# A change to a kernel

A Trainium2 kernel in raw Bass. Each change is traced through the code before it is run; then its result is given, and at the end why.

## The inputs

From the reference program:

~~~python
D_MODEL = 1024
BATCH = 1
SEQ = 512
DEPTH = 2
DEC_BATCH = 8
DEC_SEQ = 8
PAST_LEN = 256
PAGE_SIZE = 128
N_MIXERS = 2
N_A_LAYERS = (DEPTH + 1) // 2
N_B_LAYERS = DEPTH // 2
A_HEADS = 8
A_KDIM = 128
A_VDIM = 256
A_QK_WIDTH = A_HEADS * A_KDIM
A_V_WIDTH = A_HEADS * A_VDIM
A_CHUNK = 32
B_GROUPS = ((128, 1), (512, 4), (2048, 16))
B_HEADS_PER_GROUP = 4
B_HEAD_DIM = 128
B_N_HEADS = len(B_GROUPS) * B_HEADS_PER_GROUP
B_WIDTH = B_N_HEADS * B_HEAD_DIM
B_QBLOCK = 128
ROPE_THETA = 10000.0
EPS = 1e-6
kernel_name = 'hgrn2_dilated_swa_adaln_decode_step'
_drawn_inputs = setup_inputs
def setup_inputs(seed: int = 0) -> dict:
    key = jax.random.key(seed)
    ks = jax.random.split(key, 24)
    nrm = jax.random.normal
    f32 = jnp.float32
    Hg, hd = B_HEADS_PER_GROUP, B_HEAD_DIM
    return {
        'x_prompt': nrm(ks[0], (BATCH, SEQ, D_MODEL), f32),
        'x_sample': nrm(ks[1], (DEC_BATCH, DEC_SEQ, D_MODEL), f32),
        'state_hgrn': 0.5 * nrm(ks[2], (N_A_LAYERS, DEC_BATCH, A_HEADS, A_KDIM, A_VDIM), f32),
        'cache_kv_w128': nrm(ks[3], (N_B_LAYERS, DEC_BATCH, min(128, PAST_LEN), 2, Hg, hd), f32),
        'cache_kv_w512': nrm(ks[4], (N_B_LAYERS, DEC_BATCH, min(512, PAST_LEN), 2, Hg, hd), f32),
        'cache_kv_w2048': nrm(ks[5], (N_B_LAYERS, DEC_BATCH, min(2048, PAST_LEN), 2, Hg, hd), f32),
        'c_prompt': nrm(ks[6], (BATCH, D_MODEL), f32),
        'c_sample': nrm(ks[7], (DEC_BATCH, D_MODEL), f32),
        'norm_w': 1.0 + 0.01 * nrm(ks[8], (DEPTH, D_MODEL), f32),
        'ada_w': 0.5 * D_MODEL ** -0.5 * nrm(ks[9], (DEPTH, D_MODEL, 3 * D_MODEL), f32),
        'ada_b': 0.01 * nrm(ks[10], (DEPTH, 3 * D_MODEL), f32),
        'a_lower_bounds': 0.1 * nrm(ks[11], (DEPTH, A_QK_WIDTH), f32),
        'a_w_in': D_MODEL ** -0.5 * nrm(ks[12], (N_A_LAYERS, D_MODEL, 2 * A_QK_WIDTH + 2 * A_V_WIDTH), f32),
        'a_b_f': 0.1 * nrm(ks[13], (N_A_LAYERS, A_QK_WIDTH), f32),
        'a_g_norm_w': 1.0 + 0.01 * nrm(ks[14], (N_A_LAYERS, A_VDIM), f32),
        'a_w_out': A_V_WIDTH ** -0.5 * nrm(ks[15], (N_A_LAYERS, A_V_WIDTH, D_MODEL), f32),
        'b_w_in': D_MODEL ** -0.5 * nrm(ks[16], (N_B_LAYERS, D_MODEL, 4 * B_WIDTH), f32),
        'b_q_norm_w': 1.0 + 0.01 * nrm(ks[17], (N_B_LAYERS, B_HEAD_DIM), f32),
        'b_k_norm_w': 1.0 + 0.01 * nrm(ks[18], (N_B_LAYERS, B_HEAD_DIM), f32),
        'b_w_out': B_WIDTH ** -0.5 * nrm(ks[19], (N_B_LAYERS, B_WIDTH, D_MODEL), f32),
    }
def setup_inputs(seed=0):
    import zlib
    import numpy as np
    out = dict(_drawn_inputs(seed))
    spreads = {}
    factors = {'cache_kv_w128': 5.913,
     'cache_kv_w512': 8.0,
     'cache_kv_w2048': 8.0,
     'norm_w': 5.781,
     'a_g_norm_w': 8.0,
     'b_q_norm_w': 8.0,
     'b_k_norm_w': 8.0,
     'a_b_f': 3.167}
    for name, (base, spread) in spreads.items():
        noise = np.random.default_rng([zlib.crc32(name.encode()), seed]).standard_normal(out[name].shape)
        drawn = base * np.exp(spread * noise) if base else spread * noise
        out[name] = __import__('jax').numpy.asarray(drawn.astype(out[name].dtype))
    for name, factor in factors.items():
        out[name] = (out[name] * factor).astype(out[name].dtype)
    return out
~~~

## The kernel

This version passes the check below. Parts that the changes do not touch are left out, as marked.

~~~python
from contextlib import ExitStack
import numpy as np
import concourse.bass as bass
from concourse import mybir
F32 = mybir.dt.float32
F32R = mybir.dt.float32r
U8 = mybir.dt.uint8
ALU = mybir.AluOpType
ACT = mybir.ActivationFunctionType
AX_X = mybir.AxisListType.X
P = 128
D = 1024
KD = D // P
TP = 512
DB, DS = 8, 8
TS = DB * DS
T = TP + TS
# ... lines 18 to 25 left out
CH = TP // P
LEVELS = (1, 2, 4, 8, 16, 32, 64)
MASKED = 5
BL = 32
NB = CH + 1
XS = 8
BH, BHD = 12, 128
# ... lines 33 to 46 left out
def constants():
# ... lines 48 to 62 left out
    half = BHD // 2
    inv = (np.float32(THETA) ** (-np.arange(half, dtype=np.float32) / np.float32(half))).astype(np.float32)
# ... lines 65 to 67 left out
    time = 16 * i + 4 * q
# ... lines 69 to 99 left out
def program(nc, I, O):
    with ExitStack() as ctx:
# ... lines 102 to 115 left out
        ident = sb("ident", [P, P])
# ... lines 117 to 131 left out
        X = ctx.enter_context(nc.psum_tensor("X", [P, 4, 512], F32))
# ... lines 133 to 168 left out
        v0_t, v0_done = sem("v0_t"), sem("v0_done")
# ... lines 170 to 176 left out
        ss_ready, ss_mask, ss_max, ss_exp = sem("ss_ready"), sem("ss_mask"), sem("ss_max"), sem("ss_exp")
# ... lines 178 to 180 left out
        parked1, unparked1, y_t, y_read = (sem(x) for x in "parked1 unparked1 y_t y_read".split())
        y_out = [sem("y_out0"), sem("y_out1")]
# ... lines 183 to 188 left out
        zeros_done = sem("zeros_done")
# ... lines 190 to 192 left out
        def cols(w, k0, nk, c0, width):
            return w[k0 * P:(k0 + nk) * P, c0:c0 + width].rearrange("(k p) c -> p k c", p=P)
        def piece(key, w, k0, nk, c0, width, freed):
            stream.append((key, cols(w, k0, nk, c0, width), nk, width, freed))
        aw, ow, adaw = I["a_w_in"][0], I["a_w_out"][0], I["ada_w"]
        count = {"split": 0, "used": 0}
        def split_piece(key, w, k0, nk, c0, width, ticket):
            count["split"] += 1
            split_no[key] = (count["split"] - 1, ticket)
            piece(key, w, k0, nk, c0, width, (raw_split, count["split"]))
        def used_piece(key, w, k0, nk, c0, width):
            count["used"] += 1
            piece(key, w, k0, nk, c0, width, (raw_used, count["used"]))
# ... lines 206 to 230 left out
        def pair_piece(key, k0, c0, c1, ticket):
# ... lines 232 to 234 left out
            src = w[:, k0:k0 + 4, c0 // P:c1 // P + 1:(c1 - c0) // P, :]
# ... lines 236 to 272 left out
        def split_hi(key):
# ... lines 274 to 284 left out
            act.activation(w_hi[:, i % SPLITS, 0:size], raw[:, n % RAWS, 0:size], ACT.Copy).then_inc(hi_done, 1)
# ... lines 286 to 314 left out
        def row_passes(tile, k, wh, wl):
            rows = slice(tile * P, tile * P + P)
            if tile == CH:
                return ((h_hi[:, k, rows], wh), (h_hi[:, k, rows], wl))
            return ((h_hi[:, k, rows], wh), (h_lo[:, k, rows], wh), (h_hi[:, k, rows], wl))
# ... lines 320 to 333 left out
        def low_half(n, src, dst):
            nc.scalar.activation(dst, src[TS:P], ACT.Copy).then_inc(low_out, 1)
# ... lines 336 to 341 left out
        def project_ada(n, bank):
# ... lines 343 to 345 left out
            for k in range(KD):
                q = k % 4 * 32
                last = nc.tensor.matmul(PJ[q:q + 32, bank, n % 4 * P:n % 4 * P + P], scT[:, k, :], w[:, k, :],
# ... lines 349 to 362 left out
        def turn_ada(rows, c, out):
            nc.tensor.wait_ge(adr_done, c + 1)
            for q in range(4):
                last = nc.tensor.matmul(out[:, q, :], rows[:, q * P:(q + 1) * P], fold[:], start=True, stop=True)
            last.then_inc(adt_done, 1)
        def turn_ada_groups(c):
            nc.tensor.wait_ge(adr_done, c + 1)
            nc.tensor.wait_ge(ada_done, c)
            for q in range(4):
                last = nc.tensor.transpose(ada_banks[c // 11][:, q * P:(q + 1) * P], adr[:, q * P:(q + 1) * P], ident[:])
# ... lines 373 to 400 left out
        def second_norm_act(act, chain):
# ... lines 402 to 411 left out
            act.activation(h_hi[:, :, TP:T], xa[:, :, TP:T], ACT.Copy).then_inc(n_hx, 1)
# ... lines 413 to 458 left out
        def first_pe(pe):
            pe.wait_ge(s_x[0], 32)
            for k in range(KD):
# ... lines 462 to 465 left out
                rows, seqs = x_turned(k)
                for t in range(CH):
                    pe.transpose(rows[:, t * P:(t + 1) * P], x_row[:, t, k * P:(k + 1) * P], ident[:])
                pe.transpose(seqs, x_row[0:TS, CH, k * P:(k + 1) * P], ident[0:TS, 0:TS]).then_inc(x_t, 1)
                if k == 3:
                    pe.wait_ge(par_in, 16 * len(PARAMS))
                    pe.transpose(X[:, 2, 0:NPAR], par_rows, ident[0:NPAR, 0:NPAR]).then_inc(par_t, 1)
# ... lines 473 to 512 left out
        def first_act(act, chain):
# ... lines 514 to 528 left out
            copy = lambda out, src: act.activation(out, src, ACT.Copy)
            for k in range(KD):
# ... lines 531 to 535 left out
                act.activation(h_hi[:, k, 0:T], oz[:, k, :], ACT.Copy).then_inc(n_hx, 1)
# ... lines 537 to 539 left out
        def first_dve(dve, chain):
# ... lines 541 to 546 left out
            def amplitudes(half):
                k0, k1 = 4 * half, 4 * half + 4
                dve.wait_ge(adt_done, 2 * half + 2)
                read_ada(0, k0, k1, ada_t0[:, k0:k1])
                read_ada(0, KD + k0, KD + k1, ada_t0[:, KD + k0:KD + k1])
                dve.wait_ge(ada_done, 2 * half + 2)
                make_amp(0, k0, k1)
                dve.wait_ge(amp_done, half + 1)
# ... lines 555 to 558 left out
            for k in range(KD):
                dve.wait_ge(x_t, k + 1)
                rows, seqs = x_turned(k)
                dve.tensor_copy(xT[:, k, 0:TP], rows)
# ... lines 563 to 632 left out
        at = sb("at", [P, CH, P], stack=st)
# ... lines 634 to 679 left out
        def act_step(act, chain, h):
# ... lines 681 to 720 left out
            if new:
# ... lines 722 to 733 left out
                act.activation(v_[:, b, 0:CH, :].rearrange("p c v -> p (c v)"),
                               PJ[:, 0:2, :].rearrange("p e n -> p (e n)"), ACT.Copy).then_inc(pj_read[0], 1)
            if scan:
                act.wait_ge(kt_ready, g + 1)
                act.activation(kr[:].rearrange("p c k -> p (c k)"), X[:, 3, :], ACT.Copy).then_inc(kr_done, 1)
                act.wait_ge(orow_ready, g + 1)
                act.activation(orow[:], X[:, 2, 0:ADV], ACT.Copy).then_inc(orow_done, 1)
# ... lines 741 to 743 left out
                act.activation(os_[:], X[:, 2, 384:512].rearrange("p (j t) -> p j t", j=2), ACT.Copy).then_inc(os_done, 1)
            if new:
                level_exps(5 if scan else 6, XS)
            if new:
# ... lines 748 to 752 left out
                act.activation(adr[:], PJ[:, 3, :], ACT.Copy).then_inc(adr_done, 1)
# ... lines 754 to 769 left out
        def dve_gram(dve, chain, g, group):
# ... lines 771 to 782 left out
            else:
                if g >= 1:
                    dve.wait_ge(op_ready, g)
                for q in range(4):
                    r = slice(BL * q, BL * q + BL)
# ... lines 788 to 793 left out
        def dve_sub(dve, h, i):
# ... lines 795 to 798 left out
            if i < 7:
                L = LEVELS[i]
# ... lines 801 to 809 left out
        def dve_step(dve, chain, h):
# ... lines 811 to 906 left out
            def new_states(b0, ready, bank, read):
                dve.wait_ge(ready, g + 1)
                for i in range(4):
                    n = b0 + i % 2 + i // 2 * 4
                    ins = dve.scalar_tensor_tensor(out=s0[:, gb, n], in0=s0[:, gb, n],
                                                   scalar=dl[:, gb, CH + n:CH + n + 1],
                                                   in1=X[:, bank + i // 2, i % 2 * ADV:(i % 2 + 1) * ADV],
# ... lines 914 to 937 left out
        def level_blocks(i):
            L = LEVELS[i - 1]
            return tuple((x, x + L, x + L, x + 2 * L) for x in range(0, P, 2 * L))
        def wide_at(i):
            L, c0 = LEVELS[i - 1], (i - 6) * CH * BL
            return X[:, 2, c0:c0 + CH * L].rearrange("p (c t) -> p c t", c=CH)
# ... lines 944 to 967 left out
        def pe_states(pe, g):
# ... lines 969 to 971 left out
            for c in range(CH):
                pe.transpose(X[:, 3, c * P:(c + 1) * P], kh[:, c * P:(c + 1) * P], ident[:])
            pe.transpose(X[0:TS, 1, 0:P], kh[:, TP:T], ident[:]).then_inc(kt_ready, 1)
# ... lines 975 to 977 left out
            for x in range(2):
                r = slice(BL * x, BL * x + BL)
# ... lines 980 to 999 left out
        def pe_new_states(pe, g, b0, bank, ready):
            for i in range(2):
                for x in range(2):
                    r = slice(32 * x, 32 * x + 32)
                    last = pe.matmul(X[:, bank + x, i * ADV:(i + 1) * ADV], kz[r, b0 + i], v_[r, g % 2, CH],
                                     start=True, stop=True)
            last.then_inc(ready, 1)
        def pe_mean(pe, f):
# ... lines 1008 to 1013 left out
            for bank, a, z in ((0, 0, TP), (1, TP, T)):
                for j in range(1 if halved else 2):
                    last = pe.matmul(X[:, bank, 0:z - a], ones[:], sq0[:, j, a:z], start=(j == 0), stop=(halved or j == 1))
# ... lines 1017 to 1105 left out
        def oz_hi(n0, n1):
            act = nc.scalar
            act.wait_ge(pj_ready, OUT0)
            for n in range(n0, n1):
                act.wait_ge(fin_done, n + 1)
                act.activation(o_hi(n), oz[:, n, :], ACT.Copy).then_inc(oh_done, 1)
# ... lines 1112 to 1127 left out
        def in_tail(*shape):
            n = int(np.prod(shape))
            ap = tail[:, tail_at[0]:tail_at[0] + n]
            tail_at[0] += n
            assert tail_at[0] <= (2 * AH - BH) * T
            names = "abcd"[:len(shape)]
            return ap.rearrange(f"p ({' '.join(names)}) -> p {' '.join(names)}", **dict(zip(names, shape))) \
                if len(shape) > 1 else ap
        tcos = sb("tcos", [P, CH + 1, 2, BHD], stack=st2)
        tsin = sb("tsin", [P, CH + 1, 2, BHD], stack=st2)
        ra = sb("ra", [P, 2 * 2 * BHD], stack=st2)
        sq_ = sb("sq_", [P, 2 * 2 * BHD], mybir.dt.bfloat16, stack=st2)
        rb = sb("rb", [P, 2 * 2 * BHD], stack=st2)
        rows = sb("rows", [P, 2, CH + 1, 2, BHD], stack=st2)
        qkT = sb("qkT", [P, 3, 2, T], stack=st2)
        vr = sb("vr", [P, 3, CH + 1, BHD], stack=st2)
        p0_all = sb("p0", [P, CH * TP], stack=st2)
        p0 = p0_all[:, 0:2 * TP].rearrange("p (t k) -> p t k", t=CH)
        swaps = p0_all[:, 3 * TP:3 * TP + 2 * P + 8]
        p12 = sb("p12", [P, 2, CH, P], stack=st2)
        pt = sb("pt", [P, CH, TP], stack=st2)
        kvc = sb("kvc", [P, KVS, DB, BHD], stack=st2)
        kcT = sb("kcT", [P, DB, P], stack=st2)
# ... lines 1151 to 1157 stand in the diff
        prow = in_tail(3, P)
        m0 = in_tail(2 * P // 4).bitcast(U8)
        stats = in_tail(2, 3, CH)
        nm, sm = stats[:, 0], stats[:, 1]
        nat = in_tail(2, CH)
        to_rows, to_nat = swaps[:, 0:P], swaps[:, P:2 * P]
        of_r, of_t = swaps[:, 2 * P:2 * P + 4], swaps[:, 2 * P + 4:2 * P + 8]
        swap_z, swap_t, cx0 = in_tail(8 * CH), in_tail(8 * CH), in_tail(CH)
        wx, cx = (in_tail(3, CH) for _ in range(2))
        mn, den = in_tail(CH), in_tail(CH)
        nms, sms, wxs, cxs = (in_tail(3) for _ in range(4))
        mns, dens = in_tail(1), in_tail(1)
        ssum, rr = in_tail(2, 4), in_tail(2, 4)
        seq_sum = in_tail(2 * P)[0:TS]
        st2.close()
        xa = kvc[:].rearrange("p s b c -> p (s b c)")[:, 0:KD * T].rearrange("p (k t) -> p k t", k=KD)
# ... lines 1174 to 1180 stand in the diff
        masks = ((m0, masks_raw[:, 0:n0], I["c_mask0"]),
                 (m12[:].rearrange("p g k -> p (g k)"), masks_raw[:, n0:n0 + n12], I["c_mask12"]),
                 (ms_, masks_raw[0:TS, n0 + n12:n0 + n12 + MS], I["c_masks"]))
        xpark1 = nc.dram_tensor("xpark1", (P, KD * T), F32, kind="Internal").ap()
        st3 = ExitStack()
        xT2 = sb("xT2", [P, KD, T], stack=st3)
        yg2 = sb("yg2", [P, 2, TS], stack=st3)
        yr = sb("yr", [P, 2, CH + 1, P], stack=st3)
        st3.close()
        SCALE = BHD ** -0.5
        CACHES = ("cache_kv_w128", "cache_kv_w512", "cache_kv_w512", "cache_kv_w2048")
        TILE_AT = (0, TP - 320, TP - 192, TP)
        SEG = (0, 192, 512, MS)
        GROUP_OF = (0, 1, 1, 2)
        kv_total, kv_count = [], [0] * KVS
        def kv_tile(j, i):
            return (8 * j + i) % KVS
        def kv_load(sp, j, i):
            m, n, side = 8 * j + i, i % 4, i // 4
            if m == 0:
                sp.wait_ge(n_hx, 2 * KD + 1)
# ... lines 1202 to 1226 left out
        def store_k(sp, j, g):
            w = 3 * j + g
            sp.wait_ge(rows_done, 3 * w + 3)
            store_rows(sp, 0, g, j, rows[:, w % 2, :, 1, :], k_out[w % 2])
        def store_v(sp, j):
            sp.wait_ge(v0_done, j + 1)
            sp.wait_ge(pj_read[1], (ticket_a(j, 7)) // 2 + 1)
            sp.dma_start(O["kv128_prompt"][0, 0, :, 1, j, :], vr[:, 0, CH - 1, :]).then_inc(v_out, 16)
            sp.dma_start(O["kv128_sample"][0, :, :, 1, j, :].rearrange("b t c -> (b t) c"), vr[0:TS, 0, CH, :]).then_inc(v_out, 16)
            for g in (1, 2):
                store_rows(sp, 1, g, j, vr[:, g], v_out)
        after = {}
# ... lines 1239 to 1254 left out
        def chunk_in(j, g, c):
            t0, n, p, bank = chunk(c)
# ... lines 1257 to 1260 left out
            else:
                out = PJ[:, bank, :].rearrange("p (t f) -> p t f", t=2)
# ... lines 1263 to 1265 left out
        def rope_act(act, chain, j, g, c):
            t0, n, p, bank = chunk(c)
# ... lines 1268 to 1289 left out
        def rope_dve(dve, chain, j, g, c):
            t0, n, p, bank = chunk(c)
# ... lines 1292 to 1305 left out
            dst = rows[0:p, w % 2, t0:t0 + n]
# ... lines 1307 to 1313 left out
        def rope_pool(pool, j, g, c):
            t0, n, p, bank = chunk(c)
# ... lines 1316 to 1327 left out
            out = rows[0:p, (3 * j + g) % 2, t0:t0 + n].rearrange("p t s c -> p (t s c)")
# ... lines 1329 to 1366 left out
                        last.then_inc(tiles_ready, 1)
            last.then_inc(pj_ready, 1)
            pe.wait_ge(n_hx, 2 * KD + 1)
            pe.wait_ge(n_lo, 2 * KD + 1)
            for k in range(KD):
                last = product(X[:, 2, 0:256], CH, k)
                if k == 3:
                    last.then_inc(half_used, 1)
            last.then_inc(pj_ready, 1)
        def pe_rows_23s(pe, j, t):
            begin(ticket_a(j, t))
            begin(ticket_a(j, t + 1))
            for kk in range(2):
                rows_k(pe, j, t, 2, kk, kk == 0)
            for tile in (3, 4):
                last = rows_k(pe, j, t, tile, 0, True)
            last.then_inc(half_used, 1)
            for tile in (3, 4):
                rows_k(pe, j, t, tile, 1, False).then_inc(pj_ready, 1)
        def pe_v0_rows(pe, j):
            wait_read(pe, ticket_a(j, 8))
# ... lines 1388 to 1394 stand in the diff
            if g == 0 and j:
                pe.wait_ge(pt_read, 2 * (j - 1) + 1)
                pe.wait_ge(ss_mask, 3 * j)
            if g == 1 and j:
                pe.wait_ge(pt_read, 2 * j)
                pe.wait_ge(pts_read, j)
            if w:
                pe.wait_ge(qkt_read, w)
# ... lines 1403 to 1409 stand in the diff
            if j:
                pe.wait_ge(o_read, 3 * j)
                pe.wait_ge(os1_read, j)
            for r in range(CH):
                c0 = 0 if r else P
                last = pe.matmul(X[:, r, c0:2 * P], qkT[:, 0, 0, r * P:(r + 1) * P],
                                 qkT[:, 0, 1, (r - 1) * P + c0:(r + 1) * P], start=True, stop=True)
            last.then_inc(s_ready, 1)
        def pe_s12(pe, j):
            pe.wait_ge(s_mask, 3 * j + 1)
            for g in (1, 2):
                for r in range(CH):
                    last = pe.matmul(X[:, 1 + g, r * P:(r + 1) * P], qkT[:, g, 0, r * P:(r + 1) * P],
                                     qkT[:, g, 1, r * P:(r + 1) * P], start=True, stop=True)
                last.then_inc(s_ready, 1)
        def pe_kt(pe, j, n):
            pe.wait_ge(kv_in[kv_tile(j, n)], kv_value(j, n))
            if n == 0:
                pe.wait_ge(qkt_read, 3 * j + 3)
            else:
                pe.wait_ge(kc_read, 4 * j + n)
            if n == 1:
                pe.wait_ge(v0_done, j + 1)
            for b in range(DB):
                last = pe.transpose(X[:, b // 4, b % 4 * P:(b % 4 + 1) * P], kvc[:, kv_tile(j, n), b, :], ident[:])
            last.then_inc(kc_t, 1)
        def s_rows(g):
            return (PJ[0:TS, 3, 0:192], X[0:TS, 3, 0:320], X[0:TS, 2, 0:192])[g]
        def own(buf, b):
            c0 = 32 * b - DS * (b % 4)
            return buf.rearrange("p b t -> p (b t)")[:, c0:c0 + 32]
        def pe_st(pe, j, n):
            g = GROUP_OF[n]
            pe.wait_ge(kc_read, 4 * j + n + 1)
            pe.wait_ge(qs_done, 3 * j + g + 1)
            if n == 1:
                pe.wait_ge(s_mask, 3 * j + 3)
            if n == 3:
                pe.wait_ge(s_mask, 3 * j + 2)
                pe.wait_ge(swap_read, 2 * j + 1)
            out = (PJ[:, 3], X[:, 3], X[:, 3], X[:, 2])[n]
            c0 = P * (n == 2)
            for i in range(4):
                for x in range(2):
                    b = 4 * x + i
                    last = pe.matmul(out[32 * x:32 * x + 32, c0:c0 + P], own(qs, b), kcT[:, b, :], start=(i == 0), stop=(i == 3))
# ... lines 1456 to 1463 stand in the diff
                pe.wait_ge(kc_read, 4 * (n // 2) + 4)
            else:
                pe.wait_ge(s_mask, 3 * (n // 2) + 2)
            w = (8, 4)[n % 2] * CH
            pe.matmul(X[:, bank, 384:384 + w], (to_rows, to_nat)[n % 2], swap_z[:, 0:w],
                      start=True, stop=True).then_inc(swap_out, 1)
        def pe_pt0(pe, a):
            pe.wait_ge(p_scaled, 2 * a + 2)
            pe.wait_ge(kc_read, 4 * a + 4)
            for s in range(CH):
                for n in range(2 if s < CH - 1 else 1):
                    last = pe.transpose(X[:, s // 2, (s % 2 * 2 + n) * P:(s % 2 * 2 + n + 1) * P],
                                        p0[:, s + n, (1 - n) * P:(2 - n) * P], ident[:])
            last.then_inc(pt_ready, 1)
        def pe_pt12(pe, a, j):
            pe.wait_ge(p_scaled, 2 * a + 1)
            pe.wait_ge(pt_read, 2 * a + 1)
            if j < GH:
                pe.wait_ge(qkt_read, 3 * j + 1)
            for g in range(2):
                for r in range(CH):
                    last = pe.transpose(X[:, g, r * P:(r + 1) * P], p12[:, g, r, :], ident[:])
            last.then_inc(pt_ready, 1)
        def pe_pts(pe, a, j):
# ... lines 1488 to 1498 stand in the diff
                pe.wait_ge(pt_read, 2 * a + 1)
                pe.wait_ge(ss_mask, 3 * a + 3)
                for t in range(CH):
                    for s in range(max(t - 1, 0), t + 1):
                        last = pe.matmul(X[:, 3, t * P:(t + 1) * P], vr[:, 0, s, :], pt0[:, s, (t - s) * P:(t - s + 1) * P],
                                         start=(s == max(t - 1, 0)), stop=(s == t))
            else:
                pe.wait_ge(pt_read, 2 * a + 2)
                pe.wait_ge(o_read, 3 * a + g)
                for r in range(CH):
                    last = pe.matmul(X[:, 3, r * P:(r + 1) * P], vr[:, g, r, :], pt[:, g - 1, r * P:(r + 1) * P],
                                     start=True, stop=True)
            last.then_inc(o_ready, 1)
        def pe_ms(pe, a, j):
            pe.wait_ge(pts_read, a + 1)
            if j < GH:
                pe.wait_ge(qkt_read, 3 * j + 3)
            for i in range(4, 8):
# ... lines 1517 to 1525 stand in the diff
                        for x in range(2):
                            r0 = TS * half + 32 * x
                            last = pe.matmul(X[r0:r0 + 32, 2, g * P:(g + 1) * P], own(pz[:, n], 4 * x + i),
                                             kvc[:, kv_tile(a, 4 + n), 4 * x + i, :], start=(n == 2 and i == 0), stop=(i == 3))
            last.then_inc(vc_used, 1)
        def pe_turn(pe, a):
            pe.wait_ge(prow_done, a + 1)
            for g, first, half in ((0, True, 0), (1, True, 0), (1, False, 1), (2, True, 1)):
                last = pe.matmul(X[:, 2, g * TS:(g + 1) * TS], prow[:, g, :], ident[:, TS * half:TS * half + TS],
                                 start=first, stop=(g != 1 or not first))
            last.then_inc(os_turned, 1)
        def pe_attention(pe, j):
            a, old = j - 1, j > 0
            for k in range(12 if j < GH - 1 else 8):
                if k == 9:
                    pe.wait_ge(ss_mask, 3 * j + 1)
                if j == 0 and k < 2:
                    if k == 0:
                        pe_first_rows(pe)
                elif k < 8 and k % 2 == 0:
                    pe_rows_01(pe, j, k)
# ... lines 1547 to 1608 left out
            pe_pts(pe, j, GH)
            pe_pt12(pe, j, GH)
            pe_m(pe, j, 0)
            pe_ms(pe, j, GH)
            pe_m(pe, j, 1)
            pe_turn(pe, j)
            pe_m(pe, j, 2)
        AHEAD = {k: (k + 3,) for k in range(12)}
        def split_ahead(split, j, k):
            for n in AHEAD.get(k, ()):
                if j + n // 12 < GH:
                    split(("a", j + n // 12, n % 12))
        def act_attention(act, chain, j):
            a, old = j - 1, j > 0
            def qkt(g):
                w = 3 * j + g
                act.wait_ge(qkt_ready, w + 1)
                if j and g == 0:
                    act.wait_ge(ss_ready, 3 * j)
                if g == 0:
                    for s in range(2):
# ... lines 1630 to 1636 stand in the diff
                act.activation(prow.rearrange("p g c -> p (g c)"), X[:, 2, 0:3 * P], ACT.Copy).then_inc(prow_done, 1)
            def pt_out(a, i):
                act.wait_ge(pt_ready, 2 * a + i + 1)
                if i == 0:
                    act.wait_ge(v0_t, a + 1)
                x0 = 2 * TP * (1 - i)
                act.activation(pt_flat[:, x0:x0 + (2 * TP if i else 7 * P)],
                               X[:, 0:2, :].rearrange("p e n -> p (e n)")[:, 0:(2 * TP if i else 7 * P)],
                               ACT.Copy).then_inc(pt_read, 1)
            def kt(n):
                act.wait_ge(kc_t, 4 * j + n + 1)
                if 4 * j + n:
                    act.wait_ge(st_ready, 4 * j + n)
                act.activation(kcT[:].rearrange("p (e b) k -> p e (b k)", e=2), X[:, 0:2, :], ACT.Copy).then_inc(kc_read, 1)
            def exps(g):
                act.wait_ge(s_max, 3 * j + g + 1)
                for r in range(CH):
                    if g == 0:
                        x, low, total = p0[:, r, 0 if r else P:], nat[:, 0, r:r + 1], nat[:, 1, r:r + 1]
                    else:
                        x, low, total = p12[:, g - 1, r, :], nm[:, g, r:r + 1], sm[:, g, r:r + 1]
                    ins = act.activation(x, x, ACT.Exp, scale=SCALE, bias=low, accum_out=total)
                ins.then_inc(s_exp, 1)
            def exps_s(jj, g):
                act.wait_ge(ss_max, 3 * jj + g + 1)
                x = ps_[0:TS, SEG[g]:SEG[g + 1]]
# ... lines 1663 to 1667 left out
            def vt0_out():
# ... lines 1669 to 1671 left out
                for e in range(2):
                    act.activation(perm(vt0[:, 0:TP])[:, 2 * e:2 * e + 2],
                                   PJ[:, e, 0:HP].rearrange("p (r q i) -> p r q i", r=2, q=4), ACT.Copy)
                act.activation(vt0[:, TP:T], PJ[:, 1, HP:HS], ACT.Copy).then_inc(pj_read[0], 1)
            def v0_out():
                act.wait_ge(v0_t, j + 1)
                act.activation(vr[:, 0, 0:CH, :], X[:, 0, :].rearrange("p (t c) -> p t c", c=P), ACT.Copy)
                act.activation(vr[0:TS, 0, CH, :], X[0:TS, 1, 0:P], ACT.Copy).then_inc(v0_done, 1)
# ... lines 1680 to 1685 left out
            def pts_out(a):
                act.wait_ge(pts_ready, a + 1)
                act.wait_ge(zeros_done, 2)
                act.activation(pz[:, :, :, 0:DS], X[:, 2, 0:4 * TS].rearrange("p (n b t) -> p n b t", n=4, b=DB), ACT.Copy)
                act.activation(pts[0:TS], X[0:TS, 2, 4 * TS:7 * TS].rearrange("p (n t) -> p n t", n=3),
                               ACT.Copy).then_inc(pts_read, 1)
            def o1_hi(n0, n1):
                for n in range(n0, n1):
# ... lines 1694 to 1696 left out
                    act.activation(o_hi(n), oz[:, n % 3 * GH + n // 3, :], ACT.Copy).then_inc(oh_done, 1)
            for k in range(12 if j < GH - 1 else 8):
# ... lines 1699 to 1702 left out
                elif 7 <= k <= 8:
                    if k == 7:
# ... lines 1705 to 1709 left out
                        for g in range(2):
                            ins = act.activation(vr[:, 1 + g, 0:CH, :], PJ[:, 0:2, :].rearrange(
                                "p e (t g c) -> p g (e t) c", g=2, c=P)[:, g], ACT.Copy)
# ... lines 1713 to 1784 left out
        def dve_attention(dve, chain, j):
            a, old = j - 1, j > 0
            def mask(g):
# ... lines 1788 to 1791 left out
                if g == 0:
                    for t0, t1, c0 in ((0, 1, P), (1, CH, 0)):
                        ins = dve.scalar_tensor_tensor(
                            out=p0[:, t0:t1, c0:], in0=m0[:, c0:].unsqueeze(1).to_broadcast([P, t1 - t0, 2 * P - c0]),
                            scalar=NEG, in1=X[:, t0:t1, c0:2 * P], op0=ALU.mult, op1=ALU.add)
# ... lines 1797 to 1810 left out
            def mask_s(jj, g):
                dve.wait_ge(ss_ready, 3 * jj + g + 1)
# ... lines 1813 to 1815 left out
                c0, c1 = SEG[g], SEG[g + 1]
                x = ps_[0:TS, c0:c1]
                dve.scalar_tensor_tensor(out=x, in0=ms_[:, c0:c1], scalar=NEG, in1=s_rows(g),
# ... lines 1819 to 1869 left out
            def scale_p0(a):
# ... lines 1871 to 1877 left out
                for t0, t1, c0 in ((0, 1, P), (1, CH, 0)):
                    x = p0[:, t0:t1, c0:]
                    ins = dve.tensor_tensor(x, x, cx0[:, t0:t1].unsqueeze(2).to_broadcast([P, t1 - t0, 2 * P - c0]), ALU.mult)
# ... lines 1881 to 1884 left out
            def seq_scale(a):
# ... lines 1886 to 1888 left out
                for g in range(3):
                    x = ps_[0:TS, SEG[g]:SEG[g + 1]]
# ... lines 1891 to 1894 left out
                z = oz[:, a:BH:GH, TP:T]
                dve.tensor_tensor(z, z, X[:, 2, 0:3 * TS].rearrange("p (g t) -> p g t", g=3),
                                  ALU.mult).then_inc(os1_read, 1)
            def o1_lo(n0, n1):
                for n in range(n0, n1):
                    dve.wait_ge(oh_done, 2 * AH + n + 1)
                    blk = n % 3 * GH + n // 3
                    dve.tensor_tensor(oz_low[:, blk, :], oz[:, blk, :], o_hi(n).bitcast(F32),
                                      ALU.subtract).then_inc(ol_done, 1)
            for k in range(12 if j < GH - 1 else 8):
                if k >= 8 or k % 2:
                    split_ahead(split_lo, j, k)
                if old and k == 0:
                    mask_s(a, 1)
                if k < 6:
                    rope_dve(dve, chain, j, k // 2, k % 2 * 2)
                elif k == 7:
                    add_halves(AH + 4 * j + 3, PJ[:, 2, 0:256], seq_sum, vr[0:TS, 1:3, CH, :])
                elif k >= 9:
                    if k == 9:
                        mask(1)
# ... lines 1916 to 1921 stand in the diff
                if old:
                    if k == 0:
                        scale_p0(a)
                    if k == 1:
                        mask_s(a, 2)
                        seq_weigh(a)
                    if k == 3:
                        seq_scale(a)
                    if k == 4:
                        gate_o(a, 0)
                    if k == 6:
                        gate_o(a, 1)
                    if k == 7:
                        gate_o(a, 2)
                        gate_seqs(a)
                if k < 8 and k % 2 == 0:
                    split_ahead(split_lo, j, k)
                    if k < 6:
                        rope_dve(dve, chain, j, k // 2, 1)
                if k == 8:
                    mask_s(j, 0)
# ... lines 1943 to 1977 left out
            cos, sin = cs_raw[:, 0], cs_raw[:, 1]
            for s in range(2):
                for x in range(2):
                    w, w2 = (qkw[:, s, y * h:(y + 1) * h].unsqueeze(1).to_broadcast([P, CH + 1, h]) for y in (x, 1 - x))
                    dve.tensor_tensor(tcos[:, :, s, x * h:(x + 1) * h], cos, w, ALU.mult)
                    last = dve.scalar_tensor_tensor(out=tsin[:, :, s, x * h:(x + 1) * h], in0=sin,
                                                    scalar=-1.0 if x == 0 else 1.0, in1=w2, op0=ALU.mult, op1=ALU.mult)
            dve.tensor_copy(masks[1][0], masks[1][1])
        def attention_masks(dve):
            dve.tensor_copy(masks[0][0], masks[0][1])
            dve.tensor_copy(masks[2][0], masks[2][1]).then_inc(tab_done, 1)
        def load_attention_constants(sp):
            for dst, src in ((cs_raw[:, 0], I["c_cos"]), (cs_raw[:, 1], I["c_sin"]), (swaps, I["c_swap"]),
                             *((there, src) for _, there, src in masks),
                             (qkw[:, 0], I["b_q_norm_w"].partition_broadcast(P)),
                             (qkw[:, 1], I["b_k_norm_w"].partition_broadcast(P))):
                sp.dma_start(dst, src).then_inc(a_const, 16)
        def pe_y(pe, m):
            wait_read(pe, OUT1 + m)
            if m >= 2:
                pe.wait_ge(y_read, m - 1)
# ... lines 1999 to 2019 stand in the diff
            x_tiles = I["x_prompt"][0].rearrange("(t p) f -> p t f", p=P)
            sp.dma_start(ident[:], I["c_ident"]).then_inc(s_ident, 16)
            sp.dma_start(x_row[:, 0:CH, 0:D // 2], x_tiles[:, :, 0:D // 2]).then_inc(s_x[0], 16)
            sp.dma_start(x_row[0:TS, CH, :], I["x_sample"].rearrange("b t f -> (b t) f")).then_inc(s_x[0], 16)
            sp.dma_start(x_row[:, 0:CH, D // 2:D], x_tiles[:, :, D // 2:D]).then_inc(s_x[1], 16)
            def first_ada_in(c):
                for q in range(4):
                    sp.dma_start(pre[:, 4 * c + q, :].rearrange("p (k c) -> p k c", k=2),
                                 cols(adaw[0], 2 * q, 2, c * 512, 512)).then_inc(pre_in[c], 16)
            first_ada_in(0)
            for n, (key, src, nk, width, freed) in enumerate(stream):
                if n == 1:
                    first_ada_in(2)
                if n == 2:
                    first_ada_in(1)
                    first_ada_in(3)
                if n >= RAWS:
                    s, value = stream[n - RAWS][4]
                    sp.wait_ge(s, value)
                dst = raw_of(key)
                if loads_of(src) == 2:
                    for x in range(2):
                        half = (dst[:, :, x * P:(x + 1) * P], src[:, :, x, :]) if width > P else (
                            dst[:, 3 * x:3 * x + 3, :], src[:, x])
                        sp.dma_start(*half).then_inc(raw_in[n % RAWS], 16)
# ... lines 2045 to 2074 left out
                if key == ("out1", 1, 1):
# ... lines 2076 to 2079 left out
                    sp.dma_start(xT2[:].rearrange("p k t -> p (k t)"), xpark1).then_inc(unparked1, 16)
            for x in range(2):
                sp.wait_ge(y_out[x], 32 * (KD // 2))
        @block.gpsimd
        def _(pool):
            nc.gpsimd.memset(ones[:], 1.0).then_inc(ones_done, 1)
            nc.gpsimd.memset(eps[:], EPS).then_inc(ones_done, 1)
            nc.gpsimd.memset(scT[:], 0.0).then_inc(ones_done, 1)
            for n in range(3):
                s = n % 2 * 2
                pool.wait_ge(n_sq, 2 * n + 2)
                nc.gpsimd.tensor_tensor(nsq[:, s], nsq[:, s], nsq[:, s + 1], ALU.add).then_inc(sq_sum, 1)
            pool.wait_ge(n_ms, 5)
            nc.gpsimd.memset(qz[:], 0.0).then_inc(ones_done, 1)
            pool.wait_ge(ones_done, 4)
            pool.wait_ge(parked, 16)
            nc.gpsimd.tensor_tensor(twice[:], ident[:, 0:TS], ident[:, TS:P], ALU.add).then_inc(ones_done, 1)
            for h in range(AH + 1):
                if h < AH:
                    pool_scan(pool, h)
                if 1 <= h <= AH - 2:
                    pool.wait_ge(sq_done, h)
                    nc.gpsimd.tensor_tensor(sq0[:, 0], sq0[:, 0], sq0[:, 1], ALU.add).then_inc(sum_done, 1)
            pool.wait_ge(n_lo, 2 * KD + 1)
            pool.wait_ge(n_hx, 2 * KD + 1)
            pool.wait_ge(parked1, 16)
            nc.gpsimd.memset(qs, 0.0).then_inc(zeros_done, 1)
            nc.gpsimd.memset(pz[:], 0.0).then_inc(zeros_done, 1)
            pool.wait_ge(zeros_done, 1)
            pool.wait_ge(tab_done, 1)
            for j in range(GH):
                for g in range(3):
                    for c in range(3):
                        rope_pool(pool, j, g, c)
                for g in range(3):
                    pool.wait_ge(qkt_read, 3 * j + g + 1)
                    if j or g:
                        pool.wait_ge(st_ready, 4 * j + (0, 1, 3)[g])
                    nc.gpsimd.tensor_copy(qs[:, :, 0:DS], qkT[:, g, 0, TP:T].rearrange("p (b t) -> p b t", b=DB)).then_inc(qs_done, 1)
        @block.scalar
        def _(act):
            chain = Count(act, act_ch)
            act.dma_start(c_row[0:1, :], I["c_prompt"]).then_inc(s_c, 16)
            act.dma_start(c_row[1:NC_, :], I["c_sample"]).then_inc(s_c, 16)
            act.wait_ge(s_c, 32)
            act.activation(c_sg[:], c_row[:], ACT.Sigmoid).then_inc(c_sig, 1)
            row = 0
            for name, n in PARAMS:
                act.dma_start(par_rows[row:row + n, :], I[name].rearrange("l (m p) -> (l m) p", p=P)).then_inc(par_in, 16)
                row += n
            act.dma_start(fold[:], I["c_fold"]).then_inc(s_fold, 16)
            first_act(act, chain)
            split_hi(("w", 0, 2))
            for h in range(AH + 2):
                act_step(act, chain, h)
            logs_and_exps()
            for m in range(KD):
                split_out(split_hi, "out0", m)
# ... lines 2138 to 2153 left out
        def _(dve):
# ... lines 2155 to 2160 left out
            first_dve(dve, chain)
            split_lo(("w", 0, 2))
            dve.wait_ge(s_const, 16 * 3)
            dve.memset(at[:], 0.0)
            dve.tensor_copy(eye[:], lev_raw[:, MASKED * BL:])
            chain(dve.tensor_copy(lev[:].rearrange("p l t -> p (l t)"), lev_raw[:, 0:MASKED * BL]))
            for h in range(AH + 2):
                dve_step(dve, chain, h)
            dve.wait_ge(ada_done, 4 + AH)
            make_amp(1, 0, KD)
            dve.wait_ge(amp_done, 3)
            dve.wait_ge(unparked, 16)
            for m in range(KD):
                split_out(split_lo, "out0", m)
                if m == KD - 1:
                    split_lo(("a", 0, 0))
                dve_residual(dve, chain, 0, OUT0 + m, m, xT1, yg)
                amplify(m)
                if m == 3:
                    attention_tables(dve, chain)
            second_norm_dve(dve)
# ... lines 2182 to 2187 stand in the diff
            for m in range(KD):
                split_out(split_lo, "out1", m)
                dve_residual(dve, chain, 1, OUT1 + m, m, xT2, yg2)
        @block.tensor
        def _(pe):
            pe.wait_ge(ones_done, 1)
            for _ in range(WARM):
                pe.matmul(X[:, 0, 0:P], ones[:], ones[:], start=True, stop=True)
            pe.wait_ge(c_silu, 1)
            pe.wait_ge(s_ident, 16)
            for k in range(KD):
                last = pe.transpose(X[:, 3, k * NC_:(k + 1) * NC_], c_sg[:, k * P:(k + 1) * P], ident[0:NC_, 0:NC_])
            last.then_inc(c_t, 1)
            for _ in range(6):
                pe.matmul(X[:, 0, 0:P], ones[:], ones[:], start=True, stop=True)
            first_pe(pe)
            for h in range(AH + 2):
                pe_step(pe, h)
            out0_units(16)
            pe.wait_ge(ada_done, 4 + AH)
            for m in range(1, KD):
# ... lines 2209 to 2231 left out
    arrays, I, O = {}, {}, {}
# ... lines 2233 to 2236 left out
        I[name] = nc.dram_tensor(f"in_{name}_dram", a.shape, mybir.dt.from_np(a.dtype), kind="ExternalInput").ap()
# ... lines 2238 to 2242 left out
~~~

## The check

Each version is built for the chip and then run in the instruction-level simulator with its race detector on. The run must end, and the outputs must be finite and agree with the reference within bounds. A version can fail by a data race, a semaphore race, a deadlock, NaN or inf, wrong values, a read of memory that it has not written, or a refusal by the build. The simulator fills memory that was never written with NaN and refuses most reads of bytes that still belong to an earlier tile.

## Change 1, to the kernel above

~~~diff
--- before.py
+++ after.py
@@ -1151,7 +1151,7 @@
         pz = sb("pz", [P, 4, DB, 32], stack=st2)
         m12 = sb("m12", [P, 2, P], U8, stack=st2)
         MS = 4 * P + 3 * TS
-        ps_ = in_tail(MS)
+        ps_ = in_tail(MS + TS)
         ms_ = in_tail(MS // 4).bitcast(U8)[0:TS]
         pts = in_tail(3, TS)
         qs = in_tail(DB, 32)
@@ -1174,7 +1174,7 @@
         pt_flat = pt[:].rearrange("p r k -> p (r k)")
         cs_raw = pt_flat[:, 1024:1024 + 2 * (CH + 1) * 64].rearrange("p (s t c) -> p s t c", s=2, t=CH + 1)
         qkw = pt_flat[:, 512:512 + 2 * BHD].rearrange("p (s c) -> p s c", s=2)
-        vt0 = pt_flat[:, 0:T]
+        vt0 = pt_flat[:, 0:T + TS]
         pt0 = pt_flat[:, 2 * TP:4 * TP].rearrange("p (s k) -> p s k", s=CH)
         masks_raw = p0_all
         n0, n12 = 2 * P, 2 * P
@@ -1388,7 +1388,7 @@
             pe.wait_ge(s_mask, 3 * j + 1)
             for t in range(CH):
                 pe.transpose(X[:, 0, t * P:(t + 1) * P], vt0[:, t * P:(t + 1) * P], ident[:])
-            pe.transpose(X[0:TS, 1, 0:P], vt0[:, TP:T], ident[:]).then_inc(v0_t, 1)
+            pe.transpose(X[:, 1, 0:P], vt0[:, TP:TP + P], ident[:]).then_inc(v0_t, 1)
         def pe_qkt(pe, j, g):
             w = 3 * j + g
             pe.wait_ge(rows_done, 3 * w + 3)
@@ -1403,7 +1403,7 @@
             for s in range(2):
                 for t in range(CH):
                     pe.transpose(X[:, s, t * P:(t + 1) * P], rows[:, w % 2, t, s, :], ident[:])
-                last = pe.transpose(X[:, 2, s * TS:(s + 1) * TS], rows[0:TS, w % 2, CH, s, :], ident[0:TS, 0:TS])
+                last = pe.transpose(X[:, 2, s * P:(s + 1) * P], rows[:, w % 2, CH, s, :], ident[:])
             last.then_inc(qkt_ready, 1)
         def pe_s0(pe, j):
             pe.wait_ge(kc_read, 4 * j + 1)
@@ -1456,8 +1456,10 @@
             last.then_inc(st_ready, 1)
             if n != 1:
                 w = s_rows(g).shape[1]
-                pe.matmul(s_rows(g)[:, w - TS:w], qkT[:, g, 0, TP:T], qkT[:, g, 1, TP:T], start=True,
-                          stop=True).then_inc(ss_ready, 1)
+                for x in range(2):
+                    last = pe.matmul(s_rows(g)[32 * x:32 * x + 32, w - TS:w], qkT[:, g, 0, TP + 32 * x:TP + 32 * x + 32],
+                                     qkT[:, g, 1, TP:T], start=True, stop=True)
+                last.then_inc(ss_ready, 1)
         def pe_swap(pe, n, bank):
             pe.wait_ge(swap_in, n + 1)
             if n % 2:
@@ -1488,11 +1490,9 @@
             pe.wait_ge(ps_scaled, a + 1)
             if j < GH:
                 pe.wait_ge(qkt_read, 3 * j + 1)
-            for n in range(4):
-                pe.transpose(X[:, 2, n * TS:(n + 1) * TS], ps_[0:TS, TILE_AT[n]:TILE_AT[n] + P], ident[0:TS, 0:TS])
-            for g in range(3):
-                c0 = SEG[g + 1] - TS
-                last = pe.transpose(X[0:TS, 2, (4 + g) * TS:(5 + g) * TS], ps_[0:TS, c0:c0 + TS], ident[0:TS, 0:TS])
+            for n in range(7):
+                c0 = TILE_AT[n] if n < 4 else SEG[n - 3] - TS
+                last = pe.matmul(X[:, 2, n * TS:(n + 1) * TS], ps_[:, c0:c0 + P], ident[:, 0:TS], start=True, stop=True)
             last.then_inc(pts_ready, 1)
         def pe_m(pe, a, g):
             if g == 0:
@@ -1517,9 +1517,11 @@
                 pe.wait_ge(kv_in[kv_tile(a, i)], kv_value(a, i))
             for tiles in ((0, 3), (1, 2)):
                 for half, n in enumerate(tiles):
-                    if n != 2:
-                        g, r = GROUP_OF[n], slice(TS * half, TS * half + TS)
-                        pe.matmul(X[r, 2, g * P:(g + 1) * P], pts[0:TS, g, :], vr[0:TS, g, CH, :], start=True, stop=False)
+                    g = GROUP_OF[n]
+                    for x in range(2 if n != 2 else 0):
+                        r0 = TS * half + 32 * x
+                        pe.matmul(X[r0:r0 + 32, 2, g * P:(g + 1) * P], pts[:, g, 32 * x:32 * x + 32], vr[:, g, CH, :],
+                                  start=True, stop=False)
                 for i in range(4):
                     for half, n in enumerate(tiles):
                         g = GROUP_OF[n]
@@ -1630,7 +1632,7 @@
                         act.activation(perm(qkT[:, 0, s, 0:TP]), quarters(X[:, s, :]), ACT.Copy)
                 else:
                     act.activation(qkT[:, g, :, 0:TP], X[:, 0:2, :], ACT.Copy)
-                act.activation(qkT[:, g, :, TP:T], X[:, 2, 0:2 * TS].rearrange("p (s t) -> p s t", s=2),
+                act.activation(qkT[:, g, :, TP:T], X[:, 2, 0:2 * P].rearrange("p (s t) -> p s t", s=2)[:, :, 0:TS],
                                ACT.Copy).then_inc(qkt_read, 1)
             def rows_out(a):
                 act.wait_ge(vc_used, a + 1)
@@ -1916,6 +1918,11 @@
                         mask(2)
                         stats_in()
                     if k == 11:
+                        if j == 0:
+                            dve.memset(ps_[:, MS:], 0.0)
+                            dve.memset(ps_[TS:P, 0:MS], 0.0)
+                            dve.memset(pts[TS:P], 0.0)
+                            dve.memset(vr[TS:P, :, CH], 0.0)
                         stats_out()
                         weigh(P, nm, wx, mn, s_max, 3 * j + 3, c_in)
                     z_gate(k)
@@ -1999,21 +2006,21 @@
             bank = 2 * (m % 2)
             for t in range(CH):
                 pe.transpose(X[:, bank, t * P:(t + 1) * P], xT2[:, m, t * P:(t + 1) * P], ident[:])
-            pe.transpose(X[0:TS, bank + 1, 0:P], xT2[:, m, TP:T], ident[:]).then_inc(y_t, 1)
+            pe.transpose(X[:, bank + 1, 0:P], xT2[:, m, T - P:T], ident[:]).then_inc(y_t, 1)
         def act_y(act, m):
             act.wait_ge(y_t, m + 1)
             bank = 2 * (m % 2)
             if m >= 2:
                 act.wait_ge(y_out[m % 2], 32 * (m // 2))
             act.activation(yr[:, m % 2, 0:CH, :], X[:, bank, :].rearrange("p (t f) -> p t f", t=CH), ACT.Copy)
-            act.activation(yr[0:TS, m % 2, CH, :], X[0:TS, bank + 1, 0:P], ACT.Copy).then_inc(y_read, 1)
+            act.activation(yr[TS:P, m % 2, CH, :], X[TS:P, bank + 1, 0:P], ACT.Copy).then_inc(y_read, 1)
         def store_y(act, m):
             act.wait_ge(y_read, m + 1)
             f = slice(m * P, (m + 1) * P)
             act.dma_start(O["y_prompt"][0, :, f].rearrange("(t p) f -> p t f", p=P),
                          yr[:, m % 2, 0:CH, :]).then_inc(y_out[m % 2], 16)
             act.dma_start(O["y_sample"][:, :, f].rearrange("b t f -> (b t) f"),
-                         yr[0:TS, m % 2, CH, :]).then_inc(y_out[m % 2], 16)
+                         yr[TS:P, m % 2, CH, :]).then_inc(y_out[m % 2], 16)
         block = ctx.enter_context(nc.Block())
         @block.sync
         def _(sp):
@@ -2182,6 +2189,7 @@
             attention_masks(dve)
             dve.wait_ge(tab_done, 1)
             dve.wait_ge(parked1, 16)
+            dve.memset(rows[TS:P, :, CH], 0.0)
             for j in range(GH):
                 dve_attention(dve, chain, j)
             dve.wait_ge(unparked1, 16)
~~~

### Trace

1. Hunks in order.
 - `ps_` grows from 704 to 768 columns in the tail.
 - `vt0` grows from 576 to 640 columns of `pt_flat`.
 - `pe_v0_rows`: the last transpose takes 128 columns and writes all of `X[:,1,0:P]`.
 - `pe_qkt`: the sequence transpose reads all 128 partitions of `rows[...,CH,s]` and writes `X[:,2,0:256]`.
 - `pe_st`: the own-key product becomes two 32-row matmuls, with one `ss_ready` increment.
 - `pe_pts`: seven transposes become seven matmuls against `ident[:,0:TS]`.
 - `pe_ms`: the own-value product becomes two matmuls with K=128 and M=32.
 - `qkt` in ACT reads with pitch 128.
 - DVE memsets at j=0, k=11 touch `ps_`, `pts` and `vr`.
 - `pe_y`, `act_y` and `store_y` move the sample to partitions 64..127.
 - DVE memsets `rows[TS:P,:,CH]` before the attention loop.

2. Tail space. The bound is `(2 * AH - BH) * T` = 4·576 = 2304. Printed takes: `ps_` 768, `ms_` 176, `pts` 192, `qs` 256 (1392); `prow` 384, `m0` 64, `stats` 24, `nat` 8 (1872); `swap_z` 32, `swap_t` 32, `cx0` 4 (1940); `wx`, `cx` 24 and `mn`, `den` 8 (1972); four threes, 12, and two ones, 2 (1986); `ssum`, `rr` 16 (2002); `seq_sum` 256 (2258). That leaves 46 columns. The starting value of `tail_at` is in left-out lines.

3. `vt0[:, TP:TP+P]` is columns 512..639. ACT writes only 512..575. Are 576..639 written at j=0? `qkw = pt_flat[:, 512:512 + 2 * BHD]` covers 512..767, loaded by `partition_broadcast(P)` on every partition, so they hold finite norm weights. At j≥1 they hold `pt_out(a,1)`, which starts at x0=0 and writes 0..1023. The transpose puts these columns in output partitions 64..127, and `v0_out` reads only `X[0:TS, 1, 0:P]`.

4. Could those columns race? The `vt0_out` writes to 512..575 already have to follow the DMA and the DVE read of `qkw`, and the PE takes `vt0` after them. The next overwrite is `pt_out(j,1)`, behind `pt_out(j,0)` on ACT, which waits `v0_t, a + 1`. The PE read is finished by then.

5. Bank 1, quadrants 2 and 3, are new for this transpose. `pe.wait_ge(s_mask, 3*j+1)` puts it after mask(0), which reads banks 0..3 on all partitions. The earlier `kt(0)` copy of banks 0 and 1 precedes `pe_s0` through `kc_read, 4*j+1`. The following `pe_kt` n=1 waits `v0_done, j + 1`. The edges hold.

6. `pe_qkt` reads `rows` partitions 64..127. For both w%2 slots and both s, `dve.memset(rows[TS:P, :, CH], 0.0)` fills them. Does the PE read follow it? It waits `rows_done, 3*w+3`; the rope of the first chunk includes `rope_dve`, later on the same DVE queue than the memset. VectorE is strict FIFO according to the Trainium skill's PSUM page. The increment lines are left out. `rope_*` writes `rows[0:p]`; with p=64 for the sequence tile the zeros survive later passes.

7. Does that memset touch a live earlier tenant? DVE has passed the residuals, `second_norm_dve`, `tab_done` and `parked1`. The residuals need out0, which needs every scan output. `xa` lies in `kvc`, elsewhere in `st2`. Which `st` buffers lie under `rows`, and when their last DMA drains, is not printed.

8. Bank 2 columns 128..255 are newly written by `pe_qkt`. For g=0, s_rows(2) occupies columns 0..191 there, and `ss_mask, 3*j` waits for its reader. For g=1, `pts_read, j` covers the 448 columns of `pe_pts`. For g=2 the next tenant, `pe_ms`, waits `qkt_read, 3*j+3`, hence comes after. The swap outputs are at 384 and beyond. At j=0 the `product(X[:, 2, 0:256]...)` result is consumed by rope before `rows_done`. ACT reads `[:, :, 0:TS]` from pitch 128, which matches the writer.

9. `pe_st`: x=0 writes rows 0..31 from queries TP..TP+31; x=1 writes rows 32..63 from TP+32..TP+63. These are whole quadrants at legal starts. `start=True` clears only bits; the cache scores beside them are complete sums, and their data stays. `ss_ready` still rises by one, on the second matmul, and matmuls complete in program order.

10. `pe_pts`: starts are 0, 192, 320, 512, then SEG[1..3]-64 = 128, 448, 640. The last read ends at 768, exactly the new width. Each product is `ps_[:,c0:c0+128].T @ ident[:,0:64]`, giving output row m, column t = `ps_[t, c0+m]`: the transpose wanted. For n=4..6, rows 64..127 are surplus, and `pts_out` takes `X[0:TS, 2, 4*TS:7*TS]`. Could K rows 64..127 put NaN in? `dve.memset(ps_[TS:P, 0:MS], 0.0)` and `ps_[:, MS:]` leave none unwritten. Rows 0..63 of 0..703 come from `mask_s`, three groups over SEG. The order follows from `ps_scaled`, raised by `seq_scale` on DVE at j=1, after the memsets at j=0.

11. Does any memset destroy live data? At k=11, `mask_s(0,0)` has already written `ps_[0:TS, 0:192]`, but the two `ps_` memsets take partitions 64..127 or columns from 704. `pts[TS:P]` and `vr[TS:P,:,CH]` are likewise disjoint from ACT's `pts[0:TS]` and `vr[0:TS...]`. The memsets have no two-input port issue.

12. `pe_ms`, tiles (0,3): n=0 has r0 = 0, 32, columns 0..127; n=3 has r0 = 64, 96, columns 256..383. Each starts its quadrant, then the cache products accumulate with start False. Tiles (1,2): n=1 starts quadrants 0 and 1 at columns 128..255; for n=2 `range(0)` adds nothing and its first product starts at i=0 in quadrants 2 and 3. Clearing hits only finished column groups. n=2 and n=1 later sum through `pe_turn`. `pts` rows 64..127 times `vr` rows 64..127 is zero times zero, both memset.

13. `pe_y`: T-P = 448, so columns 448..575 go to partitions 0..127; the sample, 512..575, lands on 64..127. ACT copies X[64:128] to yr[64:128], and the store reads the same half. The new quadrants in banks 1 and 3 follow all attention readers through out1, and `y_read, m - 1` orders reuse. `yr` lies over `rows` at these offsets, where the other `yr` tiles already span 128 partitions.

14. Weighing: no fault follows from the printed lines. The riskiest new access is the 128-partition read of `rows` in `pe_qkt`; `dve.memset(rows[TS:P, :, CH], 0.0)` ahead of the rope work supplies its bytes. The early position of that memset over an unseen former tenant is the remaining doubt. The forecast is a pass.

Verdict before the run: it passes the check (chance of passing: 84 in 100).

### Result

The version passed the check.

## Why change 1 passed

A near version failed with a data race:

~~~text
RaceCondition: Serialization hazard (Pool instruction with Q7 core 4 writing SBUF partitions 64-79 then Pool instruction with Q7 core 0 writing SBUF partitions 64-79): the earlier instruction is Pool instruction #37 and engine Pool is only synchronized with Pool instructions through #35 when the current instruction issues; two Q7 cores both reading, or both writing, the same 16 SBUF partitions at the same time can corrupt data and hang the Pool engine (seen on trn2 hardware). Make the Pool engine wait for the earlier instruction's completion before it issues the current one.
Earlier instruction:
[cut]
~~~

From that version to this one:

~~~diff
--- before.py
+++ after.py
@@ -1491,6 +1491,4 @@
             if j < GH:
                 pe.wait_ge(qkt_read, 3 * j + 1)
-            if a == 0:
-                pe.wait_ge(zeros_done, 4)
             for n in range(7):
                 c0 = TILE_AT[n] if n < 4 else SEG[n - 3] - TS
@@ -1921,4 +1919,9 @@
                         stats_in()
                     if k == 11:
+                        if j == 0:
+                            dve.memset(ps_[:, MS:], 0.0)
+                            dve.memset(ps_[TS:P, 0:MS], 0.0)
+                            dve.memset(pts[TS:P], 0.0)
+                            dve.memset(vr[TS:P, :, CH], 0.0)
                         stats_out()
                         weigh(P, nm, wx, mn, s_max, 3 * j + 3, c_in)
@@ -2110,5 +2113,4 @@
             nc.gpsimd.memset(qs, 0.0).then_inc(zeros_done, 1)
             nc.gpsimd.memset(pz[:], 0.0).then_inc(zeros_done, 1)
-            nc.gpsimd.memset(rows[TS:P, :, CH], 0.0).then_inc(zeros_done, 1)
             pool.wait_ge(zeros_done, 1)
             pool.wait_ge(tab_done, 1)
@@ -2117,9 +2119,4 @@
                     for c in range(3):
                         rope_pool(pool, j, g, c)
-                    if j == 0 and g == 0:
-                        nc.gpsimd.memset(ps_[:, MS:], 0.0)
-                        nc.gpsimd.memset(ps_[TS:P, 0:MS], 0.0)
-                        nc.gpsimd.memset(pts[TS:P], 0.0)
-                        nc.gpsimd.memset(vr[TS:P, :, CH], 0.0).then_inc(zeros_done, 1)
                 for g in range(3):
                     pool.wait_ge(qkt_read, 3 * j + g + 1)
@@ -2193,4 +2190,5 @@
             dve.wait_ge(tab_done, 1)
             dve.wait_ge(parked1, 16)
+            dve.memset(rows[TS:P, :, CH], 0.0)
             for j in range(GH):
                 dve_attention(dve, chain, j)
~~~

The easiest place to break was the zeroing of partitions 64..127 for the new 128-row reads: `pe_qkt` on `rows`, `pe_pts` on `ps_`, `pe_ms` on `pts` and `vr`. The zeros stay right because VectorE writes them: `dve.memset(rows[TS:P, :, CH], 0.0)` ahead of the rope work, and the four memsets under `if j == 0`.

The near version put the same memsets on Pool. A Pool instruction counts its Q7 cores from its operand's start partition, so core 4 of one starting at partition 0 and core 0 of one starting at 64 both write partitions 64-79, as the message says. The message shows it, with core 0 of the later instruction writing partitions 64-79; the GPSIMD page adds that consecutive Pool instructions are no barrier between cores.

The first such pair was likely `memset(pz[:], 0.0)` followed by `memset(rows[TS:P, :, CH], 0.0)`, with no wait between. The message's operands are cut, and `pool_scan` is left out, so #37 cannot be counted. `ps_[:, MS:]` followed by `ps_[TS:P, 0:MS]` had the same form.

In the passing version, the printed Pool operands all start at partition 0, so in those each core keeps its partitions. The simulator pass says nothing further about the chip.

The trace in hindsight. Steps 6, 10 and 12 decide it: they tie the new reads of `rows`, `ps_`, `pts` and `vr` to VectorE memsets, and step 11 shows that those at k=11 spare live data. The new columns of `vt0` have no memset; step 3 finds finite values already there. The recount agrees: 2258 of 2304 tail columns from a zero start, and the last `pe_pts` window ends at 640 + 128 = 768.

Step 2 rests on the unseen start of `tail_at`; step 6 on the unseen `rows_done` increments and `chunk`; step 7 on the unseen `st` layout; and step 8's claim about `product(X[:, 2, 0:256], CH, k)` on unseen rope lines. The pass settles steps 2 and 7 for the build and the simulator's race detector.

The trace did not ask why these partition-64 memsets stand on VectorE, which is what the near version shows to matter.

To carry over. When a change adds fills of an upper partition range, check which engine issues them: on Pool, a start-64 instruction after an unwaited start-0 one that reaches past partition 63 puts two Q7 cores on the same partitions.
